# A change to a kernel

A Trainium2 kernel in raw Bass. Each change is traced through the code before it is run; then its result is given, and at the end why.

## The inputs

From the reference program:

~~~python
D_MODEL = 2048
BATCH = 1
SEQ = 256
DEPTH = 1
ATT_HEADS = 16
ATT_KV_HEADS = 2
ATT_HEAD_DIM = 64
ATT_WIDTH = ATT_HEADS * ATT_HEAD_DIM
ATT_KV_WIDTH = ATT_KV_HEADS * ATT_HEAD_DIM
WINDOW = 128
ATT_BLOCK = 128
ROPE_DIM = ATT_HEAD_DIM // 4
ROPE_THETA = 500000.0
M_HEADS = 4
M_QK_DIM = 128
M_V_DIM = 256
M_QK_WIDTH = M_HEADS * M_QK_DIM
M_WIDTH = M_HEADS * M_V_DIM
M_CHUNK = 64
CONV_WIDTH = 4
D_FF = 5632
NORM_EPS = 1e-6
NEG_INF = -1e30
N_MOD = 9
PROJ_SIZES = (ATT_WIDTH, ATT_KV_WIDTH, ATT_KV_WIDTH,
              2 * M_QK_WIDTH, M_WIDTH,
              M_HEADS, M_HEADS, M_WIDTH,
              2 * D_MODEL)
PROJ_OUT = sum(PROJ_SIZES)
kernel_name = "hybrid_swa_mlstm_macaron_adaln"
_drawn_inputs = setup_inputs
def setup_inputs(seed: int = 0) -> dict:
    key = jax.random.key(seed)
    ks = jax.random.split(key, 24)
    f32 = jnp.float32
    D = D_MODEL
    def nrm(k, shape, scale):
        return jax.random.normal(k, shape, f32) * scale
    x = nrm(ks[0], (BATCH, SEQ, D), 1.0)
    c = nrm(ks[1], (BATCH, D), 1.0)
    offset = jax.random.randint(ks[2], (BATCH, 1), 0, 4096, dtype=jnp.int32)
    positions = (offset + jnp.arange(SEQ, dtype=jnp.int32)[None, :]).astype(jnp.int32)
    return {
        'x': x,
        'c': c,
        'positions': positions,
        'w_ada': nrm(ks[3], (DEPTH, D, N_MOD * D), 0.5 * D ** -0.5),
        'b_ada': nrm(ks[4], (DEPTH, N_MOD * D), 0.02),
        'norm1_g': 1.0 + nrm(ks[5], (DEPTH, D), 0.02),
        'ffn1_w_in': nrm(ks[6], (DEPTH, D, 2 * D_FF), D ** -0.5),
        'ffn1_w_out': nrm(ks[7], (DEPTH, D_FF, D), D_FF ** -0.5),
        'norm2_g': 1.0 + nrm(ks[8], (DEPTH, D), 0.02),
        'w_in': nrm(ks[9], (DEPTH, D, PROJ_OUT), D ** -0.5),
        'conv_w': nrm(ks[10], (DEPTH, CONV_WIDTH, 2 * M_QK_WIDTH), CONV_WIDTH ** -0.5),
        'conv_b': nrm(ks[11], (DEPTH, 2 * M_QK_WIDTH), 0.02),
        'b_igate': nrm(ks[12], (DEPTH, M_HEADS), 0.1),
        'b_fgate': jnp.linspace(3.0, 6.0, M_HEADS, dtype=f32)[None, :] + nrm(ks[13], (DEPTH, M_HEADS), 0.1),
        'sinks': nrm(ks[14], (DEPTH, ATT_HEADS), 1.0),
        'mlstm_norm_g': 1.0 + nrm(ks[15], (DEPTH, M_WIDTH), 0.02),
        'w_att_up': nrm(ks[16], (DEPTH, ATT_WIDTH, D), ATT_WIDTH ** -0.5),
        'w_mlstm_up': nrm(ks[17], (DEPTH, M_WIDTH, D), M_WIDTH ** -0.5),
        'w_out': nrm(ks[18], (DEPTH, D, D), D ** -0.5),
        'norm3_g': 1.0 + nrm(ks[19], (DEPTH, D), 0.02),
        'ffn2_w_in': nrm(ks[20], (DEPTH, D, 2 * D_FF), D ** -0.5),
        'ffn2_w_out': nrm(ks[21], (DEPTH, D_FF, D), D_FF ** -0.5),
        'final_g': 1.0 + nrm(ks[22], (D,), 0.02),
    }
def setup_inputs(seed=0):
    import zlib
    import numpy as np
    out = dict(_drawn_inputs(seed))
    spreads = {}
    factors = {'b_ada': 3.692,
     'norm1_g': 8.0,
     'norm2_g': 8.0,
     'conv_b': 200.0,
     'b_igate': 200.0,
     'sinks': 64.0,
     'mlstm_norm_g': 173.365,
     'norm3_g': 24.266,
     'final_g': 22.374,
     'conv_w': 4.383}
    for name, (base, spread) in spreads.items():
        noise = np.random.default_rng([zlib.crc32(name.encode()), seed]).standard_normal(out[name].shape)
        drawn = base * np.exp(spread * noise) if base else spread * noise
        out[name] = __import__('jax').numpy.asarray(drawn.astype(out[name].dtype))
    for name, factor in factors.items():
        out[name] = (out[name] * factor).astype(out[name].dtype)
    return out
~~~

## The kernel

This version passes the check below. Parts that the changes do not touch are left out, as marked.

~~~python
from contextlib import ExitStack
import numpy as np
import concourse.bass as bass
from concourse import mybir
F32 = mybir.dt.float32
F32R = mybir.dt.float32r
I32 = mybir.dt.int32
ALU = mybir.AluOpType
ACT = mybir.ActivationFunctionType
AX = mybir.AxisListType
P = 128
NC = 512
# ... lines 13 to 19 left out
TWO_PI_A = 6.28125
# ... lines 21 to 26 left out
def build(nc, x, c, positions, w_ada, b_ada, norm1_g, ffn1_w_in, ffn1_w_out, norm2_g, w_in,
          conv_w, conv_b, b_igate, b_fgate, sinks, mlstm_norm_g, w_att_up, w_mlstm_up, w_out,
          norm3_g, ffn2_w_in, ffn2_w_out, final_g, out):
    T, D = x.shape[1], x.shape[2]
    TT = T // P
    KD = D // P
    FF = ffn1_w_out.shape[1]
    HQ = sinks.shape[1]
    ATT = w_att_up.shape[1]
    HD = ATT // HQ
    MH = b_igate.shape[1]
    MW = w_mlstm_up.shape[1]
    MV = MW // MH
    MQK2 = conv_w.shape[2]
    DK = MQK2 // (2 * MH)
# ... lines 42 to 46 left out
    OM = OV + KVW
    OMV = OM + MQK2
# ... lines 49 to 51 left out
    OG = OO + MW
# ... lines 53 to 82 left out
    for name, (kind, first) in ADA.items():
# ... lines 84 to 89 left out
        return next(k for k, (first, n) in enumerate(flush_at) if first <= half_row < first + n)
    def ada_tile(name, i, j):
        kind, first = ADA[name]
# ... lines 93 to 99 left out
    GROUPS_AT = {3: (0, 1, 2), 4: (3,), 5: (4,), 6: (5,), 7: (6, 7)}
    FIRST_AT = {0: (0, 1), 1: (2,), 2: (3,), 8: (4, 5), 9: (6,), 10: (7,)}
# ... lines 102 to 107 left out
    SH1, SC1, GT1, SH2, SC2, GT2, SH3, SC3, GT3 = range(9)
    with ExitStack() as ctx:
# ... lines 110 to 113 left out
        def sem(name):
            return ctx.enter_context(nc.semaphore(name))
# ... lines 116 to 120 left out
        act_hi = sb("act_hi", [P, KD, T], F32R)
        act_lo = sb("act_lo", [P, KD, T], F32R)
# ... lines 123 to 138 left out
        (buf_a, buf_b), (k_t, xpad, rope_t), (par_in, bada_in) = shared(
            [("buf_a", [P, TT, NC], F32), ("buf_b", [P, TT, NC], F32)],
            [("k_t", [HD, KV, T], F32), ("xpad", [P, 2, CONV - 1 + T], F32),
             ("rope_t", [P, 4, (HQ + KV) * HALF], F32)],
            [("par_in", [P, P], F32), ("bada_in", [P, 2, P], F32)])
        ident = sb("ident", [P, P])
        ones = sb("ones", [P, P])
        tri = sb("tri", [P, P])
        mask = sb("mask", [P, 2 * P])
        dg = sb("dg", [P, TT, P])
# ... lines 149 to 151 left out
        mod = sb("mod", [P, 9 * KD])
# ... lines 153 to 155 left out
        gain = sb("gain", [P, KD])
        st = sb("st", [P, 8, 2])
# ... lines 158 to 168 left out
        proj = sb("proj", [P, TT, OG])
# ... lines 170 to 174 left out
        pr = psum("pr", [P, NC])
        params_in = sem("params_in")
        rows_in = sem("rows_in")
        x_in = sem("x_in")
# ... lines 179 to 197 left out
        gt_diag = sem("gt_diag")
        gt_mm = sem("gt_mm")
        gt_ok = sem("gt_ok")
        h_ok = sem("h_ok")
        ss_ok = sem("ss_ok")
# ... lines 203 to 208 stand in the diff
        xt_lo = sem("xt_lo")
        dve_step = sem("dve_step")
        act_step = sem("act_step")
        proj_ok = sem("proj_ok")
        rope_ang = sem("rope_ang")
# ... lines 214 to 226 left out
        o_ok = sem("o_ok")
# ... lines 228 to 248 left out
        m_num = sem("m_num")
# ... lines 250 to 258 left out
        for name, src, n in (("g1", norm1_g.rearrange("a (k p) -> (a k) p", p=P), KD),
                             ("g2", norm2_g.rearrange("a (k p) -> (a k) p", p=P), KD),
                             ("g3", norm3_g.rearrange("a (k p) -> (a k) p", p=P), KD),
                             ("conv_w", conv_w.rearrange("a j (k p) -> (a j k) p", p=P), CONV * MQK2 // P),
                             ("conv_b", conv_b.rearrange("a (k p) -> (a k) p", p=P), MQK2 // P),
                             ("c", c.rearrange("a (k p) -> (a k) p", p=P), KD),
# ... lines 265 to 289 left out
        def _(sp):
            for src, n, row in par_rows:
                sp.dma_start(par_in[row:row + n, :], src).then_inc(params_in, 16)
            sp.dma_start(bada_in[:, 0, :], bada_rows[0:P, :]).then_inc(params_in, 16)
            sp.dma_start(bada_in[0:NB - P, 1, :], bada_rows[P:NB, :]).then_inc(params_in, 16)
            def load_ada(name, i, j):
                what = ada_tile(name, i, j)
                if what is None:
                    return
                tile, half_row, kt = what
                if not (isinstance(tile, int) and tile < ADA_RING):
                    sp.wait_ge(ada_done, tile - (ADA_RING - 1))
                sp.dma_start(ada_w[:, j % ADA_RING, :],
                             wada[:, bass.ds(kt, 1), ROW[half_row] * ADA_W:(ROW[half_row] + 1) * ADA_W])\
                    .then_inc(ada_in[j % ADA_RING], 16)
            def load(ph, i, j, src, kn, w=NC):
                cidx = ph.c0 + ph.per * i + j
                if not (isinstance(cidx, int) and cidx < RING):
                    sp.wait_ge(unit_used, 2 * (cidx - (RING - 1)))
                sp.dma_start(raw[:, j % RING, 0:kn, 0:w], src).then_inc(raw_in[j % RING], 16)
            def ffn_chunk(name, i, g, pos, j):
                src = w_ffn_in[int(name[3])][:, (j % 4) * 4:(j % 4) * 4 + 4, bass.ds(g * NC + (j // 4) * FF, NC)]
# ... lines 312 to 314 left out
            sp.dma_start(sink_row[:, :], sinks.broadcast_to([P, HQ])).then_inc(rows_in, 16)
            sp.dma_start(gb_row[:, 0, :], b_igate.broadcast_to([P, MH])).then_inc(rows_in, 16)
            sp.dma_start(gb_row[:, 1, :], b_fgate.broadcast_to([P, MH])).then_inc(rows_in, 16)
            sp.dma_start(h[:, :, :], x_tok).then_inc(x_in, 16)
# ... lines 319 to 322 left out
            def load_ffn(f):
                g0 = 0
                for p, ng in enumerate(PARTS):
                    name = f"ffn{f}_in{p}"
                    def ffn_in(i, first, name=name, g0=g0):
                        for j in range(8):
# ... lines 329 to 335 left out
                            if name in ADA:
                                load_ada(name, i, j)
                    over(sp, ng, ffn_in)
                    name = f"ffn{f}_out{p}"
                    def ffn_out(b, first, name=name, g0=g0, ng=ng):
                        for j in range(4):
                            src = w_ffn_out[f][:, g0 * 4 + j * ng:g0 * 4 + (j + 1) * ng, bass.ds(b * NC, NC)]
                            load(plan[name], b, j, src, ng)
                            if name in ADA:
                                load_ada(name, b, j)
                    over(sp, 4, ffn_out)
                    g0 += ng
            load_ffn(1)
            def proj_pair(name, col0):
                def body(i, first):
                    for j in range(8):
                        src = w_in_k[:, (j % 4) * 4:(j % 4) * 4 + 4,
                                     bass.ds(i * (2 * NC) + (col0 + (j // 4) * NC), NC)]
                        load(plan[name], i, j, src, 4)
                        if name in ADA:
                            load_ada(name, i, j)
                over(sp, 4, body)
            proj_pair("proj", 0)
            for j in range(4):
                load(plan["rest"], 0, j, w_in_k[:, j * 4:j * 4 + 4, 8 * NC:OG], 4, REST_W)
            proj_pair("gates", OG)
            def up(i, first):
                for j in range(4):
                    w = w_att_k if j < 2 else w_m_k
# ... lines 365 to 375 stand in the diff
                    load(plan["wout"], i, j, w_out_k[:, j * 4:j * 4 + 4, bass.ds(i * NC, NC)], 4)
                    load_ada("wout", i, j)
            over(sp, 4, wout)
            sp.wait_ge(nat_ok, plan["up"].nat0 + 4)
            sp.dma_start(fin_row[:, :], final_g.rearrange("(a d) -> a d", a=1).broadcast_to([P, D]))\
                .then_inc(fin_in, 16)
            load_ffn(2)
            for q in range(4):
                sp.wait_ge(fin_ok, q + 1)
                cols = slice((q % 2) * (D // 2), (q % 2 + 1) * (D // 2))
                sp.dma_start(out_tok[:, q // 2, cols], h[:, q // 2, cols]).then_inc(stored, 16)
            sp.wait_ge(stored, 64)
        @block.gpsimd
        def _(pool):
            pool.memset(ident[:, :], 0.0)
            pool.memset(ones[:, :], 1.0)
# ... lines 392 to 394 left out
            pool.affine_select(out=ident[:, :], in_=ident[:, :], compare_op=ALU.not_equal, fill=1.0,
# ... lines 396 to 411 left out
        def _(pe):
            def unit(ph, i, j, half, k0, n, a_hi, a_lo, bank, start, stop, w=NC):
                u = 2 * (ph.c0 + ph.per * i + j) + half
                pe.wait_ge(lo_done, u + 1)
                for kk in range(n):
                    w_hi = hi[:, (2 * j + half) % 4, kk, 0:w]
                    w_lo = lo[:, j % RING, 2 * half + kk, 0:w]
                    for tt in range(TT):
# ... lines 420 to 423 left out
                        mm = pe.matmul(ps, a_lo[:, k0 + kk, tok], w_hi, start=False,
                                       stop=stop and kk == n - 1)
                mm.then_inc(unit_used, 1)
            def transposes(nb):
                pe.wait_ge(nat_ok, nb + 1)
                for b in (0, 1):
                    for ft in (0, 1):
                        for tt in range(TT):
                            mm = pe.transpose(px[:, b, ft * T + tt * P:ft * T + (tt + 1) * P],
                                              buf_b[:, tt, (2 * b + ft) * P:(2 * b + ft + 1) * P], ident[:, :])
                    mm.then_inc(nat_tr, 1)
            def flush(half_row):
# ... lines 436 to 440 left out
                if first > 2 * GT1 + 1:
                    pe.wait_ge(gt_ok, 8 if first > 14 else 4)
                for s in range(8 * halves):
                    mm = pe.matmul(pm[:, s:s + 1], ada_acc[:, (first + s // 8) % 2, (s % 8) * P:(s % 8 + 1) * P],
                                   ones[:, 0:1], start=True, stop=True)
                mm.then_inc(flushed, 1)
            def gate_rows(n):
                pe.wait_ge(gt_diag, n + 1)
                for q in range(4):
                    if q >= 2:
                        pe.wait_ge(gt_ok, 4 * n + q - 1)
                    pe.matmul((pr, pm)[q % 2][:, :], ones[:, :], gt_row[:, q * NC:(q + 1) * NC],
                              start=True, stop=True).then_inc(gt_mm, 1)
            def in_body(ph, i, first, nat, turn_group=None, g0=0, step=None):
# ... lines 455 to 459 left out
                for n_, (j, half, k0, n) in enumerate(units(8, 4)):
                    if n_ == 8:
# ... lines 462 to 465 left out
                        elif first and ph.b0 > 0:
# ... lines 467 to 469 left out
                    if turn_group and n_ < 8:
                        pe.wait_ge(xt_lo, g0 + n_ + 1)
                    unit(ph, i, j, half, k0 % KD, n, act_hi, act_lo, pa if n_ < 8 else pb, n_ % 8 == 0, n_ % 8 == 7)
                    if turn_group and n_ < 6:
                        turn_group(n_ + 2)
            def out_phase(ph, kn, nat_last, gate=None):
                for b in range(4):
# ... lines 477 to 479 left out
                    pe.wait_ge(free, use0 + b // 2)
                    for j, half, k0, n in units(4, kn):
                        if b == 0 and k0 < 4 * (kn - 1) < k0 + n + 1 or (b == 0 and k0 == 4 * (kn - 1)):
                            pe.wait_ge(nat_lo, 2 * (nat_last + 1))
                        unit(ph, b, j, half, k0, n, hid_hi, hid_lo, bank, (j, half) == (0, 0),
# ... lines 485 to 505 stand in the diff
                for n_ in range(16):
                    j, half = FIRST_CHUNKS[n_ // 2], n_ % 2
                    g = 2 * (j % 4) + half
                    if n_ == 8:
                        flush(2)
# ... lines 511 to 513 left out
                    pe.wait_ge(xt_lo, g + 1)
                    unit(ph, 0, n_ // 2, half, 2 * g, 2, act_hi, act_lo, pa if j < 4 else pb, g == 0, g == 7)
                    if n_ in (0, 1, 8, 9):
                        norm_group(0, (2, 3, 6, 7)[n_ % 8 + 2 * (n_ // 8)])
            def ffn(f):
                for p, ng in enumerate(PARTS):
# ... lines 520 to 528 left out
                    def body(i, first):
# ... lines 530 to 532 left out
                        in_body(ph, i, first, True, turn_group=(lambda g: norm_group(n, g)) if first and p == 0 else None,
                                g0=(0, 8, 24)[n])
# ... lines 535 to 552 left out
            def proj_step(n_):
                if n_ == 6:
                    pe.wait_ge(rope_ok, 1)
                    for g in range(KV):
                        for tt in range(TT):
                            mm = pe.transpose(pr[0:HD, g * T + tt * P:g * T + (tt + 1) * P],
                                              proj[:, tt, OK + g * HD:OK + (g + 1) * HD], ident[:, :])
                    mm.then_inc(kt_mm, 1)
                if n_ in (5, 7, 9, 11):
# ... lines 562 to 566 left out
                    for qk in (0, 1):
                        for tt in range(TT):
                            cs = OM + qk * (MQK2 // 2) + hd * DK
                            mm = pe.transpose(px[:, hd % 2, qk * T + tt * P:qk * T + (tt + 1) * P],
                                              proj[:, tt, cs:cs + DK], ident[:, :])
                    mm.then_inc(m_tr, 1)
# ... lines 573 to 578 left out
            for n_, (j, half, k0, n) in enumerate(units(4, 4)):
# ... lines 580 to 586 left out
                if n_ == 7:
                    pe.wait_ge(g_diag, 1)
                    pe.wait_ge(kt_ok, 1)
                    for tt in range(TT):
                        mm = pe.matmul((pr, pm)[tt][:, :], ones[:, :], dgm[:, tt, :, :].rearrange("p a b -> p (a b)"),
                                       start=True, stop=True)
                    mm.then_inc(g_row, 1)
            def q_turn(n):
                pe.wait_ge(q_in, n + 1)
                for tt in range(TT):
                    mm = pe.transpose(px[:, 0, tt * P:(tt + 1) * P], q_st[:, tt, :], ident[:, :])
                mm.then_inc(q_mm, 1)
            def scores(n):
                pe.wait_ge(q_ok, n + 1)
                if not (isinstance(n, int) and n == 0):
                    pe.wait_ge(o_ok, n)
                for hh in (0, 1):
                    pe.matmul(pm[:, hh * P:(hh + 1) * P], q_t[:, hh, 0:P], k_g[:, 0:P], start=True, stop=True)
                    mm = pe.matmul(pr[:, hh * T:(hh + 1) * T], q_t[:, hh, P:T], k_g[:, :], start=True, stop=True)
                mm.then_inc(sc_mm, 1)
            def p_turn(n):
                pe.wait_ge(p_ok, n + 1)
                for hh in (0, 1):
                    for b in range(3):
                        mm = pe.transpose(px[:, hh, b * P:(b + 1) * P], s_sb[:, hh, b * P:(b + 1) * P], ident[:, :])
                mm.then_inc(pt_mm, 1)
            def values(n, g):
                pe.wait_ge(pt_ok, n + 1)
                for hh in (0, 1):
                    v0, v1 = (proj[:, tt, bass.ds(g * HD + OV, HD)] for tt in range(TT))
                    pe.matmul(pm[:, hh * HD:(hh + 1) * HD], p_t[:, hh, 0, :], v0, start=True, stop=True)
                    dst = pm[:, (2 + hh) * HD:(3 + hh) * HD]
                    pe.matmul(dst, p_t[:, hh, 1, :], v0, start=True, stop=False)
                    mm = pe.matmul(dst, p_t[:, hh, 2, :], v1, start=False, stop=True)
                mm.then_inc(o_mm, 1)
            def heads_step(i, n_):
                g = i // 2
                if n_ == 0:
                    pe.wait_ge(m_pad, MH)
# ... lines 626 to 634 left out
                if n_ == 4:
                    pe.wait_ge(m_a, i + 1)
                    pe.wait_ge(mx_ok, 2 * i + 1)
                    for b in range(3):
                        mm = pe.transpose(pr[:, b * P:(b + 1) * P], w_sb[:, b * P:(b + 1) * P], ident[:, :])
                    mm.then_inc(m_at, 1)
# ... lines 641 to 645 left out
                if n_ == 8:
                    pe.wait_ge(m_atok, i + 1)
                    v0, v1 = (proj[:, tt, bass.ds(i * MV + OMV, MV)] for tt in range(TT))
                    pe.matmul(pr[:, 0:MV], a_t[:, 0, :], v0, start=True, stop=True)
                    pe.matmul(pr[:, MV:2 * MV], a_t[:, 1, :], v0, start=True, stop=False)
                    pe.matmul(pr[:, MV:2 * MV], a_t[:, 2, :], v1, start=False, stop=True).then_inc(m_num, 1)
# ... lines 652 to 657 left out
                    values(2 * i + 1, g)
            over(pe, 4, lambda i, first: in_body(plan["gates"], i, first, False, step=lambda n_: heads_step(i, n_)))
            ph = plan["up"]
            def out_group(g):
                if g == 4:
                    pe.wait_ge(m_out, MH)
# ... lines 664 to 670 stand in the diff
                    out_group(1)
                for n_, (j, half, k0, n) in enumerate(units(4, 4)):
                    if n_ == 0:
                        pe.wait_ge(pa_free, ph.a0 + i)
                    if n_ == 4:
                        if not first:
                            transposes(ph.nat0 + i - 1)
                        pe.wait_ge(pb_free, ph.b0 + i)
                    if first:
                        pe.wait_ge(xt_lo, 16 + n_ + 1)
                    unit(ph, i, j, half, k0, n, act_hi, act_lo, pa if n_ < 4 else pb, n_ % 4 == 0, n_ % 4 == 3)
                    if first and n_ < 6:
                        out_group(n_ + 2)
            over(pe, 4, up)
# ... lines 685 to 688 left out
        def _(act):
            steps = [0]
            def link(ins):
                steps[0] += 1
                ins.then_inc(act_step, 1)
                act.wait_ge(act_step, steps[0])
# ... lines 695 to 722 left out
            def squares(h_blocks, b):
                act.wait_ge(h_ok, h_blocks)
                for tt in range(TT):
                    ins = act.activation(buf_b[:, tt, :], h[:, tt, b * NC:(b + 1) * NC], ACT.Square,
                                         accum_out=ss4[:, tt, b:b + 1])
                ins.then_inc(ss_ok, 1)
            def out_phase(ph, kn, nat_last, gate=None, scale=1.0, sq=None):
                for b in range(4):
                    for n_, (j, half, k0, n) in enumerate(units(4, kn)):
# ... lines 732 to 734 left out
                        if b == 1 and n_ == 3 and gate is not None:
                            for q in range(4):
                                act.wait_ge(gt_mm, 4 * gate + q + 1)
                                act.activation(gt_row[:, q * NC:(q + 1) * NC], (pr, pm)[q % 2][:, :],
                                               ACT.Copy, scale=scale).then_inc(gt_ok, 1)
                        if b > 0 and n_ == 5 and sq is not None:
                            squares(sq + b, b - 1)
            def turn_affine(g, count, scale, bias):
                act.wait_ge(xt_mm, count + 1)
                if count >= 2:
                    act.wait_ge(xt_lo, count - 1)
                if scale is None:
                    act.copy(buf_a[:, g % 2, :], px[:, g % 2, :]).then_inc(xt_f, 1)
                    return
                for k in (0, 1):
                    kt = 2 * g + k
# ... lines 751 to 769 stand in the diff
                    act.wait_ge(unit_used, 2 * (k.c0 + k.per * i) + (12 if first else 8))
                    if not (isinstance(i, int) and k.nat0 + i == 0):
                        act.wait_ge(nat_ok, k.nat0 + i)
                    act.activation(buf_a[:, :, :], pa[:, :, :], ACT.Silu).then_inc(pa_free, 1)
                return run
            def ffn(f, mid):
                for p, ng in enumerate(PARTS):
# ... lines 777 to 780 left out
                    out_phase(plan[name], ng, ph.nat0 + ng - 1,
                              gate={"ffn1_out0": 0, "ffn2_out0": 2}.get(name), scale=0.5,
                              sq=(8 if f == 1 else 24) if p == 2 else None)
            act.wait_ge(par_ok, 1)
            act.activation(cond[:, :], par[:, PAR["c"]:PAR["c"] + KD], ACT.Silu).then_inc(cond_ok, 1)
            act.wait_ge(rope_ang, 1)
            act.activation(ang[:, 6:8, :, :], ang[:, 4:6, :, :], ACT.Sin).then_inc(trig_ok, 1)
            act.wait_ge(x_in, 16)
            act.wait_ge(bada_ok, 1)
            for b in range(3):
                for tt in range(TT):
                    ins = act.activation(buf_b[:, tt, :], h[:, tt, b * NC:(b + 1) * NC], ACT.Square,
                                         accum_out=ss4[:, tt, b:b + 1])
                link(ins)
            for tt in range(TT):
                ins = act.activation(buf_b[:, tt, :], h[:, tt, 3 * NC:], ACT.Square, accum_out=ss4[:, tt, 3:4])
            ins.then_inc(ss_ok, 4)
# ... lines 798 to 809 left out
            def proj_step(n_):
                if n_ == 9:
                    act.wait_ge(kt_mm, 1)
                    act.copy(k_t[:, :, :], pr[0:HD, :].rearrange("p (g t) -> p g t", g=KV)).then_inc(kt_ok, 1)
# ... lines 814 to 824 left out
            for n_, (j, half, k0, n) in enumerate(units(4, 4)):
# ... lines 826 to 832 left out
                if n_ == 5:
                    act.wait_ge(m_conv, MH)
                    for hd in range(MH):
                        for qk in (0, 1):
                            cb = PAR["conv_b"] + qk * MH + hd
                            dst = m_cols(hd, qk)
                            ins = act.activation(dst, dst, ACT.Silu, bias=par[:, cb:cb + 1])
                    ins.then_inc(m_qk, 1)
            act.wait_ge(g_row, 1)
            act.copy(r_row[:, :, 0:P], pr[:, :].rearrange("p (a t) -> p a t", a=MH))
            act.copy(r_row[:, :, P:T], pm[:, :].rearrange("p (a t) -> p a t", a=MH)).then_inc(g_rowok, 1)
            gp = plan["gates"]
            def rest_evac(n_):
# ... lines 846 to 848 left out
                act.copy(proj[:, :, 8 * NC:OG], pa[:, :, 0:REST_W]).then_inc(pa_free, 1)
            def pair_in(n):
# ... lines 851 to 853 left out
                act.copy(q_st[:, :, :], proj[:, :, bass.ds(n * (2 * HD), 2 * HD)]).then_inc(q_in, 1)
            def pair_q(n, g):
# ... lines 856 to 858 left out
                act.copy(q_t[:, 1, :], px[HD:2 * HD, 0, 0:T]).then_inc(q_ok, 1)
            def pair_exp(n):
                act.wait_ge(mx_ok, n + 1)
                act.activation(m_st[:, 6, :], m_st[:, 5, :], ACT.Exp)
                for hh in (0, 1):
                    for b, cols in ((0, slice(0, P)), (1, slice(P, 3 * P))):
                        o = 2 * b + hh
                        ins = act.activation(s_sb[:, hh, cols], s_sb[:, hh, cols], ACT.Exp,
                                             bias=m_st[:, 4, o:o + 1], accum_out=m_st[:, 7, o:o + 1])
                ins.then_inc(p_ok, 1)
# ... lines 869 to 872 left out
            def heads_step(i, n_):
                if n_ == 0:
                    pair_in(2 * i)
                    act.wait_ge(m_qk, 1)
                    for qk in (0, 1):
                        src = proj[:, :, bass.ds(i * DK + (OM + qk * (MQK2 // 2)), DK)]
                        ins = act.copy(mq_t[:, qk, :].rearrange("p (t c) -> p t c", t=TT), src)
                    ins.then_inc(m_q, 1)
# ... lines 881 to 891 left out
                if n_ == 7:
                    act.wait_ge(m_at, i + 1)
                    act.copy(a_t[:, :, :], pr[:, 0:3 * P].rearrange("p (b t) -> p b t", b=3)).then_inc(m_atok, 1)
# ... lines 895 to 898 left out
                if n_ == 12:
                    act.wait_ge(m_h, i + 1)
                    for tt in range(TT):
                        ins = act.activation((w_sb, s_sb[:, 0, :])[tt][:, 0:MV], proj[:, tt, bass.ds(i * MV + OMV, MV)],
                                             ACT.Square, accum_out=h_sq[:, 0, tt, bass.ds(i, 1)])
                    ins.then_inc(m_ss, 1)
# ... lines 905 to 912 left out
            ph = plan["up"]
            def m_group(g):
                turn_affine(g, 16 + g, lambda k: par[:, PAR["mg"] + k - 8:PAR["mg"] + k - 7], lambda k: 0.0)
            def up(i, first):
                for n_, (j, half, k0, n) in enumerate(units(4, 4)):
                    split(ph, i, j, half, n)
                    if first and n_ == 2:
                        act.wait_ge(m_var, 1)
                        act.activation(h_sq[:, 2, :, :], h_sq[:, 1, :, :], ACT.Sqrt).then_inc(m_rt, 1)
                    if first:
                        for g in OUT_AT.get(n_, ()):
                            if g < 4:
                                turn_affine(g, 16 + g, None, None)
                            else:
                                m_group(g)
                    if first and n_ == 3:
                        act.activation(proj[:, :, OO:OG], proj[:, :, OO:OG], ACT.Sigmoid).then_inc(proj_ok, 1)
# ... lines 930 to 933 left out
                            act.wait_ge(pb_free, gp.b0 + 4)
                        for c0 in (0, D):
                            g_ = gates[:, :, bass.ds(i * NC + c0, NC)]
                            act.activation(g_, g_, ACT.Sigmoid).then_inc(gate_sig, 1)
                if not first:
                    nat_evac_at(ph.nat0 + i - 1, i - 1)
# ... lines 940 to 945 stand in the diff
        def _(dve):
            steps = [0]
            def link(ins):
                steps[0] += 1
                ins.then_inc(dve_step, 1)
                dve.wait_ge(dve_step, steps[0])
            def split(ph, i, j, half, n, w=NC):
# ... lines 953 to 955 left out
                dve.tensor_tensor(lo[:, j % RING, s, 0:w], raw[:, j % RING, s, 0:w],
                                  hi[:, (2 * j + half) % 4, 0:n, 0:w].bitcast(F32), ALU.subtract)\
                    .then_inc(lo_done, 1)
            def ada(name, i, j):
                what = ada_tile(name, i, j)
                kind = ADA[name][0]
                if what is None:
                    if j == 0:
                        dve.wait_ge(flushed, flush_no(ADA[name][1] - 2) + 1)
                        dve.memset(ada_acc[:, ADA[name][1] % 2, :], 0.0).then_inc(ada_zero, 1)
                    return
                tile, half_row, kt = what
                dve.wait_ge(ada_in[j % ADA_RING], 16 * ada_use(name, i, j))
                wt = ada_w[:, j % ADA_RING, :]
                acc = ada_acc[:, half_row % 2, :]
                if isinstance(kt, int) and kt == 0:
                    if half_row > 1:
                        dve.wait_ge(flushed, flush_no(half_row - 2) + 1)
                    dve.tensor_scalar(acc, wt, cond[:, 0:1], None, ALU.mult).then_inc(ada_done, 1)
                    return
                dve.wait_ge(ada_done, tile - 1 if kind == "pair" else tile)
                if kind == "late":
                    dve.wait_ge(ada_zero, 1)
                dve.scalar_tensor_tensor(out=acc, in0=wt, scalar=cond[:, bass.ds(kt, 1)], in1=acc,
                                         op0=ALU.mult, op1=ALU.add).then_inc(ada_done, 1)
            def ada_use(name, i, j):
# ... lines 982 to 987 stand in the diff
                dve.wait_ge(flushed, e + 1)
                for k in range(halves):
                    row = ROW[first + k]
                    cols = slice(8 * row, 8 * (row + 1))
                    ins = dve.tensor_tensor(mod[:, cols], pm[:, 8 * k:8 * (k + 1)], bada[:, cols], ALU.add)
                ins.then_inc(mod_ok, 1)
            def nat_evac(nb, slot):
                for b in (0, 1):
                    dve.wait_ge(nat_hi, 2 * nb + b + 1)
                    k = 4 * slot + 2 * b
                    dve.tensor_tensor(hid_lo[:, bass.ds(k, 2), :], px[:, b, :].rearrange("p (k t) -> p k t", k=2),
                                      hid_hi[:, bass.ds(k, 2), :].bitcast(F32), ALU.subtract).then_inc(nat_lo, 1)
            def hidden(ph, i):
                dve.wait_ge(unit_used, 2 * (ph.c0 + ph.per * (i + 1)))
                dve.wait_ge(pa_free, ph.a0 + i + 1)
                dve.tensor_tensor(buf_b[:, :, :], buf_a[:, :, :], pb[:, :, :], ALU.mult)\
# ... lines 1004 to 1022 left out
            def add_out(ph, b, gate):
                bank, free = (pa, pa_free) if b % 2 == 0 else (pb, pb_free)
                dve.wait_ge(unit_used, 2 * (ph.c0 + ph.per * (b + 1)))
                if b == 0:
                    dve.wait_ge(gt_ok, 4 * gate + 4)
                row = gt_row[:, b * NC:(b + 1) * NC].unsqueeze(1).broadcast_to([P, TT, NC])
                dve.tensor_tensor(buf_a[:, :, :], bank[:, :, :], row, ALU.mult).then_inc(free, 1)
# ... lines 1030 to 1032 left out
                dve.tensor_tensor(hs, hs, buf_a[:, :, :], ALU.add).then_inc(h_ok, 1)
            def out_phase(name, kn, nat_last, hid_tail, gate, flush_m=(), diag_m=None):
                ph = plan[name]
                for b in range(4):
                    for n_, (j, half, k0, n) in enumerate(units(4, kn)):
# ... lines 1038 to 1043 left out
                        if n_ == 7 and b == 0:
# ... lines 1045 to 1047 left out
                            if diag_m is not None:
# ... lines 1049 to 1051 left out
                                dve.tensor_tensor(gt_row[:, :].rearrange("p (k q) -> p k q", k=KD), idb, col,
                                                  ALU.mult).then_inc(gt_diag, 1)
# ... lines 1054 to 1056 left out
            def rstd(n):
                dve.wait_ge(ss_ok, 4 * n + 4)
                link(dve.tensor_reduce(st[:, 0, :], ss4[:, :, :], AX.X, ALU.add))
                dve.tensor_scalar(st[:, 1, :], st[:, 0, :], 1.0 / D, EPS, ALU.mult, ALU.add).then_inc(rt_ok, 1)
                dve.wait_ge(rt_ok, 2 * n + 2)
                link(dve.reciprocal(st[:, 3, :], st[:, 2, :]))
                newton(st[:, 3, :], st[:, 1, :], st[:, 4, :], st[:, 5, :], st[:, 6, :])
            def newton(r, v, t0, t1, res):
                link(dve.tensor_tensor(t0, r, r, ALU.mult))
                link(dve.tensor_tensor(t1, t0, v, ALU.mult))
                link(dve.tensor_scalar(t1, t1, -0.5, 1.5, ALU.mult, ALU.add))
                link(dve.tensor_tensor(res, r, t1, ALU.mult))
            def turn_split(groups, count0):
                for g in groups:
                    dve.wait_ge(xt_f, count0 + g + 1)
                    src = buf_a[:, g % 2, :].rearrange("p (k t) -> p k t", k=2)
                    ks = slice(2 * g, 2 * g + 2)
                    dve.tensor_copy(act_hi[:, ks, :], src).then_inc(xt_hi, 1)
                    dve.wait_ge(xt_hi, count0 + g + 1)
                    dve.tensor_tensor(act_lo[:, ks, :], src, act_hi[:, ks, :].bitcast(F32), ALU.subtract)\
                        .then_inc(xt_lo, 1)
            def diagonals(n):
                rstd(n)
                for tt in range(TT):
                    dve.tensor_scalar(dg[:, tt, :], ident[:, :], st[:, 6, tt:tt + 1], None, ALU.mult)
            def gains(sc, g, k0, k1, ready):
                if (sc, k0) == (SC1, 0):
                    dve.wait_ge(mod_ok, 1)
                elif sc == SC1:
                    dve.wait_ge(mod_ok, 2)
# ... lines 1087 to 1098 stand in the diff
                    ph = plan[name]
                    ffn_in(name, ng, mid)
                    oname = f"ffn{f}_out{p}"
                    tail = out_phase(oname, ng, ph.nat0 + ng - 1, lambda: hidden(ph, ng - 1),
                                    0 if f == 1 else 2,
                                    flush_m={"ffn1_out0": (4,), "ffn1_out1": (7,), "ffn1_out2": (10,),
                                             "ffn2_out0": (16,)}.get(oname, ()),
                                    diag_m={"ffn1_out0": GT1, "ffn2_out0": GT3}.get(oname))
                    nxt = {"ffn1_out0": 6, "ffn1_out1": 9}.get(oname)
# ... lines 1108 to 1116 left out
            def angles():
                dve.wait_ge(rows_in, 64)
                link(dve.tensor_copy(st[:, 7, :], pos_i[:, :]))
                base = ang[:, 0, :, :]
                link(dve.tensor_tensor(base, st[:, 7, :].unsqueeze(2).broadcast_to([P, TT, HALF]),
                                       inv_f[:, :].unsqueeze(1).broadcast_to([P, TT, HALF]), ALU.mult))
                dve.tensor_scalar(ang[:, 2, :, :], base, 1.0 / (2 * np.pi), None, ALU.mult)
                link(dve.tensor_scalar(ang[:, 3, :, :], base, 1.0 / (2 * np.pi), 0.25, ALU.mult, ALU.add))
                link(dve.tensor_scalar(ang[:, 2:4, :, :], ang[:, 2:4, :, :], ROUND_MAGIC, None, ALU.add))
                link(dve.tensor_scalar(ang[:, 2:4, :, :], ang[:, 2:4, :, :], ROUND_MAGIC, None, ALU.subtract))
                for part in (TWO_PI_A, TWO_PI_B, TWO_PI_C):
                    src = (base, base) if part == TWO_PI_A else (ang[:, 4, :, :], ang[:, 5, :, :])
                    dve.scalar_tensor_tensor(out=ang[:, 4, :, :], in0=ang[:, 2, :, :], scalar=-part, in1=src[0],
                                             op0=ALU.mult, op1=ALU.add)
                    link(dve.scalar_tensor_tensor(out=ang[:, 5, :, :], in0=ang[:, 3, :, :], scalar=-part, in1=src[1],
                                                  op0=ALU.mult, op1=ALU.add))
                link(dve.tensor_scalar(ang[:, 5, :, :], ang[:, 5, :, :], float(np.pi / 2), None, ALU.add))
# ... lines 1134 to 1141 left out
            dve.wait_ge(bada_ok, 1)
            dve.wait_ge(cond_ok, 1)
            angles()
            diagonals(0)
            over(dve, 4, lambda i, first: [ada("start0", i, j) for j in range(8)])
            def first_norm(n_):
# ... lines 1148 to 1166 stand in the diff
                dve.wait_ge(pa_free, ph.a0 + 3)
                dve.wait_ge(pb_free, ph.b0 + 2)
                HR = HQ + KV
                for tt in range(TT):
                    qk = proj[:, tt, 0:OV].rearrange("p (h d) -> p h d", d=HD)
                    x1, x2 = qk[:, :, 0:HALF], qk[:, :, HALF:ROT]
                    sin = ang[:, 6, tt, :].unsqueeze(1).broadcast_to([P, HR, HALF])
                    cos = ang[:, 7, tt, :].unsqueeze(1).broadcast_to([P, HR, HALF])
                    r = [rope_t[:, k, :].rearrange("p (h d) -> p h d", d=HALF) for k in range(4)]
                    dve.tensor_tensor(r[0], x1, cos, ALU.mult)
                    dve.tensor_tensor(r[1], x2, sin, ALU.mult)
                    dve.tensor_tensor(r[2], x2, cos, ALU.mult)
                    link(dve.tensor_tensor(r[3], x1, sin, ALU.mult))
                    dve.tensor_tensor(x1, r[0], r[1], ALU.subtract)
                    link(dve.tensor_tensor(x2, r[2], r[3], ALU.add))
                dve.memset(xpad[:, :, 0:CONV - 1], 0.0).then_inc(rope_ok, 1)
            def conv(hd):
                dve.wait_ge(m_pad, hd + 1)
                dve.wait_ge(rope_ok, 1)
                for s in range(CONV):
                    for qk in (0, 1):
                        cw = PAR["conv_w"] + s * (MQK2 // P) + qk * MH + hd
                        src = xpad[:, qk, s:s + T].rearrange("p (t c) -> p t c", t=TT)
                        dst = m_cols(hd, qk)
                        if s == 0:
                            ins = dve.tensor_scalar(dst, src, par[:, cw:cw + 1], None, ALU.mult)
                        else:
                            ins = dve.scalar_tensor_tensor(out=dst, in0=src, scalar=par[:, cw:cw + 1],
                                                           in1=dst, op0=ALU.mult, op1=ALU.add)
                    if s < CONV - 1:
                        link(ins)
                ins.then_inc(m_conv, 1)
# ... lines 1199 to 1215 left out
            for n_, (j, half, k0, n) in enumerate(units(4, 4)):
# ... lines 1217 to 1230 left out
                if n_ == 6:
# ... lines 1232 to 1237 left out
                    for tt in range(TT):
                        ins = dve.tensor_tensor(dgm[:, tt, :, :], ident[:, :].unsqueeze(1).broadcast_to([P, MH, P]),
# ... lines 1240 to 1242 left out
            count = [0]
            def chain(i, ins):
                count[0] += 1
                ins.then_inc(dve_step, 1)
                dve.wait_ge(dve_step, heads_base + i * HEAD_LINKS + count[0])
            def soft_a(i, n):
# ... lines 1249 to 1262 left out
                dve.tensor_scalar(m_st[:, 4, :], m_st[:, 3, :], -1.0, None, ALU.mult).then_inc(mx_ok, 1)
# ... lines 1264 to 1267 left out
            def att_out(n):
                dve.wait_ge(o_mm, n + 1)
                for b in range(TT):
                    dst = proj[:, b, bass.ds(n * (2 * HD), 2 * HD)].rearrange("p (a d) -> p a d", a=2)
                    src = pm[:, 2 * b * HD:2 * (b + 1) * HD].rearrange("p (a d) -> p a d", a=2)
                    ins = dve.tensor_tensor(dst, src, m_st[:, 8, 2 * b:2 * b + 2].unsqueeze(2).broadcast_to([P, 2, HD]),
                                            ALU.mult)
                ins.then_inc(o_ok, 1)
            def heads_step(i, n_):
# ... lines 1277 to 1311 left out
                if n_ == 11:
                    dve.wait_ge(m_num, i + 1)
                    for tt in range(TT):
                        ins = dve.tensor_scalar(proj[:, tt, bass.ds(i * MV + OMV, MV)], pr[:, tt * MV:(tt + 1) * MV],
                                                m_st[:, 11, 2 + tt:3 + tt], None, ALU.mult)
                    ins.then_inc(m_h, 1)
# ... lines 1318 to 1333 left out
            def head_norms():
                dve.wait_ge(m_ss, MH)
# ... lines 1336 to 1343 left out
            def head_gates():
                dve.wait_ge(proj_ok, 1)
                for hd in range(MH):
                    for tt in range(TT):
                        vs = slice(OMV + hd * MV, OMV + (hd + 1) * MV)
                        os = slice(OO + hd * MV, OO + (hd + 1) * MV)
                        ins = dve.scalar_tensor_tensor(out=proj[:, tt, vs], in0=proj[:, tt, vs],
                                                       scalar=h_sq[:, 3, tt, hd:hd + 1], in1=proj[:, tt, os],
                                                       op0=ALU.mult, op1=ALU.mult)
                    ins.then_inc(m_out, 1)
            ph = plan["up"]
            def mix_a(i):
                dve.wait_ge(unit_used, 2 * (ph.c0 + ph.per * i) + 4)
                dve.wait_ge(gate_sig, 2 * i + 1)
                dve.wait_ge(xt_lo, 24)
                dve.tensor_tensor(buf_a[:, :, :], pa[:, :, :], gates[:, :, bass.ds(i * NC, NC)], ALU.mult)\
                    .then_inc(pa_free, 1)
            def mix_b(i):
                dve.wait_ge(unit_used, 2 * (ph.c0 + ph.per * i) + 8)
                dve.wait_ge(gate_sig, 2 * i + 2)
                dve.tensor_tensor(buf_b[:, :, :], pb[:, :, :], gates[:, :, bass.ds(i * NC + D, NC)], ALU.mult)\
# ... lines 1365 to 1367 left out
                dve.tensor_tensor(buf_b[:, :, :], buf_b[:, :, :], buf_a[:, :, :], ALU.add).then_inc(nat_ok, 1)
            def up(i, first):
                for n_, (j, half, k0, n) in enumerate(units(4, 4)):
# ... lines 1371 to 1373 left out
                            mix_b(i - 1)
                    if first and n_ == 2:
                        head_norms()
                    if first:
                        turn_split(OUT_AT.get(n_, ()), 16)
                    if first and n_ == 3:
# ... lines 1380 to 1389 stand in the diff
            tail2 = out_phase("wout", 4, ph.nat0 + 3, lambda: mix_b(3), 1, flush_m=(14,), diag_m=GT2)
            def mid3(n_):
# ... lines 1392 to 1398 stand in the diff
            for q in range(4):
                cols = slice((q % 2) * (D // 2), (q % 2 + 1) * (D // 2))
                dve.scalar_tensor_tensor(out=h[:, q // 2, cols], in0=h[:, q // 2, cols],
                                         scalar=st[:, 6, q // 2:q // 2 + 1], in1=fin_row[:, cols],
                                         op0=ALU.mult, op1=ALU.mult).then_inc(fin_ok, 1)
_INS = ['x', 'c', 'positions', 'w_ada', 'b_ada', 'norm1_g', 'ffn1_w_in', 'ffn1_w_out', 'norm2_g', 'w_in',
# ... lines 1405 to 1422 left out
~~~

## The check

Each version is built for the chip and then run in the instruction-level simulator with its race detector on. The run must end, and the outputs must be finite and agree with the reference within bounds. A version can fail by a data race, a semaphore race, a deadlock, NaN or inf, wrong values, a read of memory that it has not written, or a refusal by the build. The simulator fills memory that was never written with NaN and refuses most reads of bytes that still belong to an earlier tile.

## Change 1, to the kernel above

~~~diff
--- before.py
+++ after.py
@@ -203,6 +203,7 @@
         rt_ok = sem("rt_ok")
         diag_ok = sem("diag_ok")
         gain_ok = sem("gain_ok")
+        rms_row = sem("rms_row")
         xt_mm = sem("xt_mm")
         xt_f = sem("xt_f")
         xt_hi = sem("xt_hi")
@@ -365,11 +366,11 @@
                     load(plan["up"], i, j, w[:, (j % 2) * 4:(j % 2) * 4 + 4, bass.ds(i * NC, NC)], 4)
                     if not first:
                         load_ada("up", i, j)
-                if first:
-                    sp.wait_ge(o_ok, HQ // 2)
-                    sp.wait_ge(m_num, MH)
-                    for j in range(4):
-                        load_ada("up", i, j)
+                    elif j == 1:
+                        sp.wait_ge(o_ok, HQ // 2)
+                        sp.wait_ge(m_num, MH)
+                        for tile in range(4):
+                            load_ada("up", i, tile)
             over(sp, 4, up)
             def wout(i, first):
                 for j in range(4):
@@ -485,21 +486,29 @@
                              k0 + n == 4 * kn)
                         if b == 0 and (j, half) == (1, 1):
                             transposes(nat_last)
-            def turn(g, count, src, diag):
+            def turn(g, count, src):
                 if count >= 2:
                     pe.wait_ge(xt_f, count - 1)
                 for k in (0, 1):
                     for tt in range(TT):
                         dst = px[:, g % 2, k * T + tt * P:k * T + (tt + 1) * P]
-                        if diag:
-                            mm = pe.matmul(dst, src(tt, 2 * g + k), dg[:, tt, :], start=True, stop=True)
-                        else:
-                            mm = pe.transpose(dst, src(tt, 2 * g + k), ident[:, :])
+                        mm = pe.transpose(dst, src(tt, 2 * g + k), ident[:, :])
                 mm.then_inc(xt_mm, 1)
             def norm_group(n, g):
                 if g == 0:
+                    if n == 0:
+                        pe.wait_ge(x_in, 16)
+                    else:
+                        pe.wait_ge(h_ok, (0, 9, 25)[n])
+                if g == 2:
+                    pe.wait_ge(h_ok, (0, 12, 28)[n])
+                turn(g, (0, 8, 24)[n] + g, lambda tt, k: h[:, tt, k * P:(k + 1) * P])
+                if g == 1:
                     pe.wait_ge(diag_ok, n + 1)
-                turn(g, (0, 8, 24)[n] + g, lambda tt, k: h[:, tt, k * P:(k + 1) * P], True)
+                    if n > 0:
+                        pe.wait_ge(gt_ok, 4 * n)
+                    pe.matmul(pr[:, 0:T], ones[:, :], dg[:, :, :].rearrange("p a b -> p (a b)"),
+                              start=True, stop=True).then_inc(rms_row, 1)
             def first_body(ph):
                 norm_group(0, 0)
                 norm_group(0, 1)
@@ -664,7 +673,7 @@
                 if g == 0:
                     pe.wait_ge(o_ok, HQ // 2)
                 turn(g, 16 + g, lambda tt, k: proj[:, tt, k * P:(k + 1) * P] if k < 8
-                     else proj[:, tt, OMV + (k - 8) * P:OMV + (k - 7) * P], False)
+                     else proj[:, tt, OMV + (k - 8) * P:OMV + (k - 7) * P])
             def up(i, first):
                 if first:
                     out_group(0)
@@ -751,19 +760,22 @@
                     ins = act.activation(buf_a[:, g % 2, k * T:(k + 1) * T], px[:, g % 2, k * T:(k + 1) * T],
                                          ACT.Identity, scale=scale(kt), bias=bias(kt))
                 ins.then_inc(xt_f, 1)
+            def root_table():
+                act.activation(st[:, 2, :], ones[:, 0:TT], ACT.Sqrt)
             def root(n):
                 act.wait_ge(rt_ok, 2 * n + 1)
                 act.activation(st[:, 2, :], st[:, 1, :], ACT.Sqrt).then_inc(rt_ok, 1)
             def norm(n, h_blocks, sh, g0, n_):
                 if n_ == (3 if n > 0 else 0):
                     if n > 0:
+                        root_table()
                         squares(h_blocks, 3)
                         root(n)
                     act.wait_ge(diag_ok, n + 1)
                 for g in (FIRST_AT if n == 0 else GROUPS_AT).get(n_, ()):
                     if (n, g) == (0, 4):
                         act.wait_ge(gain_ok, 1)
-                    turn_affine(g, g0 + g, lambda k: gain[:, k:k + 1], lambda k: mod[:, sh * KD + k:sh * KD + k + 1])
+                    turn_affine(g, g0 + g, lambda k: gain[:, k:k + 1], lambda k: 0.0)
             def silu(k):
                 def run(i):
                     first = isinstance(i, int) and k.nat0 + i == 0
@@ -940,6 +952,7 @@
             over(act, 4, up)
             out_phase(plan["wout"], 4, ph.nat0 + 3, gate=1, sq=12)
             ffn(2, lambda n_: norm(2, 16, SH3, 24, n_))
+            root_table()
             squares(28, 3)
             root(3)
         @block.vector
@@ -982,6 +995,22 @@
                 tiles = 4 if ADA[name][0] == "one" else 8
                 it = i - 1 if ADA[name][0] == "late" else i
                 return ada_first[name] // ADA_RING + (tiles // ADA_RING) * it + j // ADA_RING + 1
+            def norm_split(groups, n, sh, count0):
+                for g in groups:
+                    dve.wait_ge(xt_f, count0 + g + 1)
+                    dve.wait_ge(rms_row, n + 1)
+                    t = buf_a[:, g % 2, :].rearrange("p (k t) -> p k t", k=2)
+                    link(dve.tensor_tensor(t, t, pr[:, 0:T].unsqueeze(1).broadcast_to([P, 2, T]), ALU.mult))
+                    shift = [mod[:, sh * KD + 2 * g + k:sh * KD + 2 * g + k + 1] for k in (0, 1)]
+                    for k in (0, 1):
+                        ins = dve.tensor_scalar(act_hi[:, 2 * g + k, :], t[:, k, :], shift[k], None, ALU.add)
+                    ins.then_inc(xt_hi, 1)
+                    dve.wait_ge(xt_hi, count0 + g + 1)
+                    for k in (0, 1):
+                        ins = dve.scalar_tensor_tensor(out=act_lo[:, 2 * g + k, :], in0=t[:, k, :], scalar=shift[k],
+                                                       in1=act_hi[:, 2 * g + k, :].bitcast(F32),
+                                                       op0=ALU.add, op1=ALU.subtract)
+                    ins.then_inc(xt_lo, 1)
             def mod_row(half_row):
                 e = flush_no(half_row)
                 first, halves = flush_at[e]
@@ -1087,12 +1116,12 @@
                 dve.scalar_tensor_tensor(out=gain[:, k0:k1], in0=mod[:, sc * KD + k0:sc * KD + k1], scalar=1.0,
                                          in1=par[:, PAR[g] + k0:PAR[g] + k1], op0=ALU.add, op1=ALU.mult)\
                     .then_inc(ready, 1)
-            def norm(n, sc, g, g0, n_):
+            def norm(n, sh, sc, g, g0, n_):
                 if n_ == 3:
                     diagonals(n)
                     dve.wait_ge(mod_ok, flush_no(2 * sc + 1) + 1)
                     gains(sc, g, 0, KD, diag_ok)
-                turn_split(GROUPS_AT.get(n_, ()), g0)
+                norm_split(GROUPS_AT.get(n_, ()), n, sh, g0)
             def ffn(f, mid):
                 for p, ng in enumerate(PARTS):
                     name = f"ffn{f}_in{p}"
@@ -1148,19 +1177,19 @@
                 if n_ == 0:
                     mod_row(0)
                     gains(SC1, "g1", 0, KD // 2, diag_ok)
-                turn_split(FIRST_AT.get(n_, ()) if n_ < 8 else (), 0)
+                norm_split(FIRST_AT.get(n_, ()) if n_ < 8 else (), 0, SH1, 0)
                 for tile in START1_TILES.get(n_, ()):
                     ada("start1", tile // 8, tile % 8)
                 if n_ == 7:
                     mod_row(2)
                     gains(SC1, "g1", KD // 2, KD, gain_ok)
-                turn_split(FIRST_AT.get(n_, ()) if n_ >= 8 else (), 0)
+                norm_split(FIRST_AT.get(n_, ()) if n_ >= 8 else (), 0, SH1, 0)
             tail = ffn(1, first_norm)
             def mid2(n_):
                 if n_ == 3:
                     tail()
                     mod_row(11)
-                norm(1, SC2, "g2", 8, n_)
+                norm(1, SH2, SC2, "g2", 8, n_)
             ph = plan["proj"]
             def rope():
                 dve.wait_ge(trig_ok, 1)
@@ -1380,10 +1409,9 @@
                         head_gates()
                     if half == 1 and not first:
                         ada("up", i, j)
+                    if first and n_ >= 4:
+                        ada("up", i, n_ - 4)
                 mix_a(i)
-                if first:
-                    for j in range(4):
-                        ada("up", i, j)
                 if not first:
                     nat_evac(ph.nat0 + i - 1, i - 1)
             over(dve, 4, up)
@@ -1392,7 +1420,7 @@
                 if n_ == 3:
                     tail2()
                     mod_row(15)
-                norm(2, SC3, "g3", 24, n_)
+                norm(2, SH3, SC3, "g3", 24, n_)
             ffn(2, mid3)()
             rstd(3)
             dve.wait_ge(fin_in, 16)
~~~

### Trace

1. The hunks in order:
 - New semaphore `rms_row`.
 - Sync queue, `up`: on the first trip four ada loads move to after `j == 1`; waits on `o_ok`, `m_num`.
 - PE: `turn` loses the `diag` form. `norm_group` waits on `x_in` or `h_ok`, transposes `h` into `px`, then at `g == 1` multiplies `ones` by `dg` into `pr[:, 0:T]` and increments `rms_row`.
 - PE `out_group`: argument dropped.
 - ACT: `root_table` writes `st[:, 2, :]`; the `turn_affine` bias becomes 0.0.
 - DVE: new `norm_split` on `buf_a`, `pr`, `mod`, `act_hi`, `act_lo`; `norm` takes `sh`; the ada "up" calls move to `n_ >= 4`. The final `root_table()` precedes `squares(28, 3)`.

2. Sync queue. Trip 0: loads j=0 and j=1, then waits for `o_ok` 8 and `m_num` 4, then four ada loads, then loads j=2, 3. Could the waits need the later loads? `o_ok` and `m_num` come from the heads loop of the "gates" phase, whose loads were queued earlier. The DVE consumes `ada("up", i, n_ - 4)` for n_ = 4..7, so j = 0..3, the same four tiles in the same order. Closed.

3. Norm 0. PE waits `x_in` 16 and transposes groups 0 and 1, then `pe.wait_ge(diag_ok, n + 1)` with 1. DVE supplies it in `first_norm(0)`: `gains(SC1, "g1", 0, KD // 2, diag_ok)` stands before `norm_split`. The matmul then increments `rms_row` to 1, which is what DVE waits for. ACT waits `diag_ok` 1 and `xt_mm` 1, then gives `xt_f` 1. No cycle. `dg` is written before the gains instruction that raises `diag_ok`. Whether PE has seen `ident` before these transposes rests on lines left out.

4. Operands of `norm_split`. The multiply has one PSUM input (`pr`) and one SBUF input, legal under the Trainium skill's PSUM page, which allows at most one PSUM tensor input. It is in place on equal patterns and linked before `t` is read. The high part is rounded to F32R from t + shift; the low part is (t + shift) − high. The arithmetic is the old x·r·gain + shift: ACT applies gain first, the row of rstd comes next, shift last. A sum over partitions of ones times diag(r) gives r per token on every partition. Correct.
 `buf_a` reuse: ACT waits `xt_lo` count − 1 before it refills a slot. Closed.

5. The `pr` bank. For n = 0 the next printed writer is `gate_rows(0)`, which waits `gt_diag` 1; DVE raises that in ffn1_out0, after all its `norm_split` reads. For n = 1 PE waits `gt_ok` 4, the ACT reads of gate 0 finished. The K transposes into `pr` in `proj_step(6)` wait `rope_ok`, which DVE raises after its splits. Closed.

6. Which `h_ok` values exist? `add_out` ends with `.then_inc(h_ok, 1)`, one per block b, four per out phase. ffn1 has three parts (`p == 2` is the last, with names `ffn1_out0` to `ffn1_out2`), so it takes the count from 0 to 12. The ACT constants agree: `sq=(8 if f == 1 else 24) if p == 2`, where `squares(sq + b, b - 1)` at b = 1 waits 9. "wout" has `sq=12`, so it runs 12 to 16. ffn2 runs 16 to 28: its last part starts at 24, and the end is `squares(28, 3)`.

7. The new waits for n = 1: `(0, 9, 25)[1]` = 9 at group 0 and `(0, 12, 28)[1]` = 12 at group 2. Groups 0 and 1 read `h` columns 0 to 511, block 0, which is complete at 9 (8 + 1). Groups 2 to 7 reach columns 512 to 2047, complete at 12. DVE reaches 12 through `tail()` in `mid2(3)`, which needs only PE units from ffn1_out2. Good.

8. The new waits for n = 2. Which count belongs to that norm? It is the norm before ffn2: ACT calls `ffn(2, lambda n_: norm(2, 16, SH3, 24, n_))` with `h_blocks` 16, and DVE calls `norm(2, SH3, SC3, "g3", 24, n_)` in `mid3`, passed to `ffn(2, mid3)`. On PE, `g0=(0, 8, 24)[n]` is in `ffn`, and 24 is the base for this norm, so n = 2 there. The complete `h` at this point is 16 and block 0 of wout is 13.
 PE however waits `pe.wait_ge(h_ok, (0, 9, 25)[n])` with 25. Could 25 be reached while PE is stopped? Increments 17 to 20 come from `add_out` for ffn2_out0, which waits `unit_used` from PE units of that phase. Those units stand after ffn2_in0 in PE's queue.

9. Could PE run ffn2_in0 without this wait? The first unit there waits `pe.wait_ge(xt_lo, g0 + n_ + 1)` = 25. `xt_lo` 25 comes from DVE's split of group 0, which waits `xt_f` 25, which ACT gives after `xt_mm` 25, which PE raises only in `turn(0, 24, ...)`, after the `h_ok` wait. The exact line that calls `turn_group(0)` is left out, but any position leads to the same cycle: the group-0 turn requires `h_ok` 25, and `h_ok` can pass 16 only after ffn2's units.
 So PE stops for ever with `h_ok` at 16. DVE and ACT stop behind `xt_mm` 25, and the output stores never start. A count of 25 would suit the last part of ffn2, not this norm.

10. Remaining places. `root_table` overwrites `st[:, 2, :]`: the previous reader, DVE's `reciprocal` in `rstd(n - 1)`, is linked before `diag_ok`, which ACT waited for. The later `root` waits on `rt_ok`, behind `ss_ok` from the `squares` that follow `root_table`. Closed.
 `px` in norm 1 is now written earlier, at `h_ok` 9: the previous `px` contents were evacuated before PE's `nat_lo` wait in b == 0 of the out phase. Closed.
 The shifts in `mod` are written by DVE; `norm` waits `mod_ok` through row 2·sc + 1, past the shift rows; for norm 0 `mod_row(0)` and `mod_row(2)` precede, and `gains` waits `mod_ok` 1 and 2 behind them, ahead of the splits. Closed on the printed lines.

11. Weighing: the earlier norms run through; no race or illegal operand was found ahead of ffn2. The `h_ok` target of 25 before ffn2, where the count can be at most 16, holds on every schedule. The forecast is a deadlock.

Verdict before the run: it deadlocks (chance of passing: 3 in 100).

### Result

The version deadlocked.

~~~text
DeadlockException: Deadlock detected!
simulate(): machine quiescent with 5 timeline(s) still parked — deadlock:
  Core 0: PE waits for DVE, DVE waits for ACT, ACT waits for PE.
  The program has branches, so an instruction said to be still to come may never run.
  Core 0: PE is stuck at I-7605 (EventSemaphore, just before kernel.py:495): h_ok (Sem131) is 16 and must be >= 25. DVE I-16495 (TensorTensor, kernel.py:1062) would add 1, but comes 161 instructions after I-16121, where DVE is stuck; 11 more instructions would add to it.
  Core 0: DVE is stuck at I-16121 (EventSemaphore, just before kernel.py:1003): xt_f (Sem138) is 24 and must be >= 25. ACT I-12301 (Activation, kernel.py:760) would add 1, but comes 2 instructions after I-12299, where ACT is stuck; 7 more instructions would add to it.
  Core 0: ACT is stuck at I-12299 (EventSemaphore, just before kernel.py:760): xt_mm (Sem137) is 24 and must be >= 25. PE I-7609 (Matmult, kernel.py:495) would add 1, but comes 4 instructions after I-7605, where PE is stuck; 7 more instructions would add to it.
  Core 0: PL is stuck at I-17110 (EventSemaphore, just after kernel.py:402): barrier_Pool_Activation_PE_DVE_SP_gather (Sem96) is 0 and must be >= 4. SP I-17107 (Drain, just after kernel.py:387) would add 1, but comes 197 instructions after I-1753, where SP is stuck; 3 more instructions would add to it.
  ... the rest is left out
~~~

## Trying a fix

Steps 8 and 9 found this fault: the last entry of `(0, 9, 25)[n]` stops PE with `h_ok` at 16, so `xt_mm` and `xt_f` stay at 24 and ACT and DVE follow. The wait for group 2, `(0, 12, 28)[n]`, has the same slip. The counts of `wout` are 13 and 16.

~~~diff
--- before.py
+++ after.py
@@ -500,7 +500,7 @@
                         pe.wait_ge(x_in, 16)
                     else:
-                        pe.wait_ge(h_ok, (0, 9, 25)[n])
+                        pe.wait_ge(h_ok, (0, 9, 13)[n])
                 if g == 2:
-                    pe.wait_ge(h_ok, (0, 12, 28)[n])
+                    pe.wait_ge(h_ok, (0, 12, 16)[n])
                 turn(g, (0, 8, 24)[n] + g, lambda tt, k: h[:, tt, k * P:(k + 1) * P])
                 if g == 1:
~~~

Group 0 and 1 of the norm before ffn2 read block 0 of `h`, complete at 13; group 2 onward needs 16, which `tail2()` reaches without any ffn2 unit. ACT still holds its writes to `buf_a` behind `diag_ok` 3. The new risk is the earlier transpose into `px` and the row in `pr` for this norm, never yet run. `nat_lo` and `gt_ok` 8 should cover them, as their counterparts did in the second norm, so a pass is likely. Chance of passing: 90 in 100.

The patched version passed the check.

The run confirms both new entries, 13 and 16, in the simulator; the patched version was not run on a chip. The patch cures the fault: each wait for n = 2 now asks for the blocks of `h` that its groups read, as 9 and 12 do for n = 1. It gives up no part of the change and keeps the early transposes of groups 0 and 1. The run did not test either entry alone.

## Why change 1 failed

A wait can never be met if it needs increments that depend on instructions behind it in the same engine's queue; that `h_ok` cannot pass 16 there follows from the code's own counts. Before the change `norm_group` waited only on `diag_ok`. For the norm before ffn2, DVE raises that after `rstd`, which needs `squares` with `h_blocks` 16, so all of `h` was complete without a count of its own on PE.

A chip would hang as well; the Trainium skill's page on debugging hangs names unsatisfiable semaphore waits as a cause.

The trace in hindsight. The forecast was right. Steps 8 and 9 decided it and hold. Step 9 left open where `turn_group(0)` is called, since that line is left out, and did not need it; the message shows PE stopped before the transposes of group 0. Step 3 left the readiness of `ident` open, and the ordering for `px` in step 10 leaned on partly printed code; the pass of the patched version, which differs only in the two counts, shows no such fault in the simulator. Step 8 did not name the second entry, 28, which would also block.

To carry over. When a change adds waits on a semaphore that counts over the whole kernel, count the increments that can precede each wait, per index value, and check that none of those needed comes from work queued behind the wait.
